# A change to a kernel

A Trainium2 kernel in raw Bass. Each change is traced through the code before it is run; then its result is given, and at the end why.

## The inputs

From the reference program:

~~~python
D_MODEL = 1024
BATCH = 1
SEQ = 256
DEPTH = 2
D_FF = 2816
FFN_HALF = 0.5
DN_HEAD_DIM = 128
DN_HEADS = D_MODEL // 128
DN_WIDTH = DN_HEADS * DN_HEAD_DIM
DN_CONV = 4
DN_CHUNK = 64
SB_HEAD_DIM = 128
SB_HEADS = D_MODEL // 128
SB_WIDTH = SB_HEADS * SB_HEAD_DIM
SB_BLOCK = 128
IN_SIZES = (3 * DN_WIDTH, DN_WIDTH, DN_HEADS, DN_HEADS, SB_WIDTH, SB_WIDTH, SB_WIDTH, D_MODEL, D_MODEL)
N_IN = 4 * DN_WIDTH + 2 * DN_HEADS + 3 * SB_WIDTH + 2 * D_MODEL
RMS_EPS = 1e-6
L2_EPS = 1e-6
HEAD_DIM = 64
MLA_HEADS = 6
MLA_NOPE = 64
MLA_ROPE = 32
MLA_V = 64
MLA_Q_RANK = 256
MLA_KV_RANK = 128
ROPE_THETA = 10000.0
MLA_Q_BLOCK = 128
MOBA_HEADS = 6
MOBA_BLOCK = 256
MOBA_TOPK = 3
MOBA_Q_CHUNK = 32
DIL_PATTERNS = ((128, 1), (512, 4), (2048, 16))
DIL_GROUP_HEADS = 4
DIL_HEADS = DIL_GROUP_HEADS * len(DIL_PATTERNS)
N_ALIBI = DIL_HEADS + MOBA_HEADS
N_BRANCHES = 3
NORM_EPS = 1e-6
NEG_INF = -1e30
MLA_IN = MLA_Q_RANK + MLA_KV_RANK + MLA_ROPE
MLA_OUT = MLA_HEADS * MLA_V
def setup_inputs(seed=0):
    out = dict(first_inputs(seed))
    for name, value in second_inputs(seed + 1).items():
        if name != "x":
            out[name + "_2"] = value
    return out
def setup_inputs(seed=0):
    import zlib
    import numpy as np
    out = dict(_drawn_inputs(seed))
    spreads = {}
    factors = {'ffn1_norm_2': 8.0,
     'mix_norm_2': 8.0,
     'q_norm_2': 8.0,
     'kv_norm_2': 8.0,
     'ffn2_norm_2': 8.0,
     'final_norm_2': 5.171}
    for name, (base, spread) in spreads.items():
        noise = np.random.default_rng([zlib.crc32(name.encode()), seed]).standard_normal(out[name].shape)
        drawn = base * np.exp(spread * noise) if base else spread * noise
        out[name] = jnp.asarray(drawn.astype(out[name].dtype))
    for name, factor in factors.items():
        out[name] = (out[name] * factor).astype(out[name].dtype)
    return out
~~~

## The kernel

This version passes the check below. Parts that the changes do not touch are left out, as marked.

~~~python
from contextlib import ExitStack
import numpy as np
import concourse.bass as bass
from concourse import mybir
F32 = mybir.dt.float32
F32R = mybir.dt.float32r
ACT = mybir.ActivationFunctionType
ALU = mybir.AluOpType
AX = mybir.AxisListType
ds = bass.ds
P = 128
D = 1024
# ... lines 13 to 23 left out
HEADS = 8
# ... lines 25 to 51 left out
    at, where = 0, {}
# ... lines 53 to 115 left out
        self.base, self.loads, self.items, self.before = base, list(loads), items, before
# ... lines 117 to 154 left out
def build(nc, a, consts_dram, out_dram):
    where = const_table()[1]
    ncol = max(b for _, b in where.values())
    with ExitStack() as ctx:
        top = [(nc.sbuf_base + 63) // 64 * 64]
        def put(name, shape, dt=F32, at=None):
            here = top[0] if at is None else at
            t = nc.alloc_sbuf_tensor_at(name, [P] + shape, dt, offset=here)
            size = 4 * int(np.prod(shape))
            if at is None:
                top[0] = (here + size + 63) // 64 * 64
            assert here + size <= nc.sbuf_usable_end, (name, here + size, nc.sbuf_usable_end)
            return t
# ... lines 168 to 189 left out
        beyond = shared + 94208
# ... lines 191 to 207 left out
        C = {k: consts[:, lo:hi] for k, (lo, hi) in where.items()}
        ident, ones = C["ident"], C["ones"]
        bank = [ctx.enter_context(nc.psum_tensor(f"bank{b}", [P, 512], F32)) for b in range(8)]
        pair = [b[:, :].rearrange("p (c t) -> p c t", c=2) for b in bank]
        def sem(name):
            return ctx.enter_context(nc.semaphore(name))
# ... lines 214 to 273 left out
        b4 = [b[:, :].rearrange("p (h n) -> p h n", h=4) for b in bank]
        def tok(c):
            return slice(P * c, P * c + P)
        def bc(ap, n):
            return ap.unsqueeze(2).to_broadcast([P, ap.shape[1], n])
        def over(ap, n):
            return ap.unsqueeze(1).to_broadcast([P, n, ap.shape[1]])
        def rows(w):
            return w.rearrange("(k p) n -> p k n", p=P)
        def cols(w, at, n=256):
# ... lines 284 to 313 left out
        def split_lo(dve, p, j):
            slot, kind = j % RING, p.items[j][0]
            dve.wait_ge(s_hi, p.base + (j + 1))
            dve.tensor_tensor(lo_of(kind, slot), as_loaded(kind, slot),
                              hi_of(kind, slot).bitcast(F32), ALU.subtract).then_inc(s_lo, 1)
        def split_lo_half(dve, p, j, h, done):
# ... lines 320 to 322 left out
            dve.tensor_tensor(w_lo[slot][:, s], raw[slot][:, s], w_hi[slot][:, s].bitcast(F32),
                              ALU.subtract).then_inc(done, 1)
# ... lines 325 to 381 left out
        def bring_gain(sp, p, row):
            sp.lower_val(row.offset * 4)
            sp.wait_ge(s_lo, p.raw_freed(0))
            sp.dma_start(gain[:, :], row.partition_broadcast(P)).then_inc(s_gain, 16)
        def update_dve(dve, q, c, order, done, scale):
# ... lines 387 to 391 left out
            dve.scalar_tensor_tensor(out=x[:, t, half(n)], in0=bank[2 * t + n][:, :], scalar=scale,
                                     in1=x[:, t, half(n)], op0=ALU.mult, op1=ALU.add).then_inc(s_x, 1)
# ... lines 394 to 398 left out
        def gain_dve(dve, q, c, order):
# ... lines 400 to 402 left out
            dve.tensor_tensor(xg[:, c, :], x[:, t, half(n)], gain[:, half(n)], ALU.mult).then_inc(s_xg, 1)
        def first_gain_dve(dve, c):
            t, n = BY_HALVES[c]
            dve.wait_ge(s_xT, c + 1)
            dve.tensor_tensor(b4[2 * t + n], b4[2 * t + n], bc(C["first_gain"][:, 4 * n:4 * n + 4], P),
                              ALU.mult).then_inc(s_x0, 1)
        def low_dve(dve, q, c, order):
            src, hi, lo = turned_x(order, c)
            dve.wait_ge(s_xhi, 4 * q + (c + 1))
            dve.tensor_tensor(lo, src, hi.bitcast(F32), ALU.subtract).then_inc(s_xlo, 1)
# ... lines 413 to 441 left out
        def keep_warm(pe, b, n):
            for i in range(n):
                pe.matmul(b4[b], zeros[:, :], over(zeros[:, :], 4), start=(i == 0), stop=(i == n - 1))
# ... lines 445 to 483 left out
        def first_ffn_dve(dve, p, update):
            def low(h, ready, count, done):
                dve.wait_ge(ready, count)
                dve.tensor_tensor(first_rows(w_lo, h), first_rows(raw, h), first_rows(w_hi, h).bitcast(F32),
                                  ALU.subtract).then_inc(done, 1)
            def second_item(h, ready, count, done):
                s = slice(1024 * h, 1024 * h + 1024)
                dve.wait_ge(ready, count)
                dve.tensor_tensor(w_lo[1][:, s], raw[1][:, s], w_hi[1][:, s].bitcast(F32), ALU.subtract).then_inc(done, 1)
            def low_block(k):
                s = slice(512 * k, 512 * k + 512)
                dve.wait_ge(s_first_hi, k + 1)
                dve.tensor_tensor(w_lo[0][:, s], raw[0][:, s], w_hi[0][:, s].bitcast(F32),
                                  ALU.subtract).then_inc(s_first_lo, 1)
# ... lines 498 to 559 left out
        def from_mixer_dve(dve, q, p, update):
# ... lines 561 to 565 left out
            dve.tensor_tensor(first_rows(w_lo, 0), first_rows(raw, 0), first_rows(w_hi, 0).bitcast(F32),
                              ALU.subtract).then_inc(s_late_lo, 1)
# ... lines 568 to 588 left out
        def turn_vecs_pe(pe):
            pe.wait_ge(s_gains, 16 * n_gains)
            for b in range(4):
                n = ROWS1 if b < 2 else ROWS2
                mm = pe.transpose(bank[7][:, P * b:P * b + n], vrows[0:n, b, :], ident[0:n, 0:n])
            mm.then_inc(s_vT, 1)
        def vecs_dve(dve):
            dve.wait_ge(s_vT, 1)
            for b in range(4):
                n = ROWS1 if b < 2 else ROWS2
                ins = dve.tensor_copy(vecs[b // 2][:, b % 2, 0:n], bank[7][:, P * b:P * b + n])
            ins.then_inc(s_vecs, 1)
            dve.wait_ge(s_rest, 16 * n_rest)
            dve.tensor_copy(ident_r[:, :], ident)
# ... lines 603 to 608 stand in the diff
            act.wait_ge(s_x, 4 * q + (c + 1))
            act.activation(squared[:, t, half(n)], x[:, t, half(n)], ACT.Square,
                           accum_out=squares[:, c:c + 1]).then_inc(s_sq, 1)
            act.drain()
        def token_root_act(act, q, t):
            act.wait_ge(s_base, NT * (q // 3) + (t + 1))
            act.activation(root[:, t:t + 1], squares[:, 2 * t + 1:2 * t + 2], ACT.Sqrt, bias=mean_square[:, t:t + 1],
                           scale=1.0 / D).then_inc(s_root, 1)
        def to_mixer_act(act, q, p, high_of_rows):
# ... lines 618 to 634 left out
        def mean_square_dve(dve, q, t):
            dve.wait_ge(s_sq, mixers(q) + (2 * t + 1))
            dve.tensor_scalar(mean_square[:, t:t + 1], squares[:, 2 * t:2 * t + 1], 1.0 / D, EPS, ALU.mult,
                              ALU.add).then_inc(s_base, 1)
        def scaled_gain_dve(dve, q, t):
# ... lines 640 to 644 left out
            for n in range(2):
                dve.scalar_tensor_tensor(out=xg[:, 2 * t + n, :], in0=x[:, t, half(n)], scalar=rstd[:, t:t + 1],
                                         in1=gain[:, half(n)], op0=ALU.mult, op1=ALU.mult).then_inc(s_xg, 1)
# ... lines 648 to 746 left out
        def ffn_pe(pe, p, q, f):
            early, rows_first, h0 = f == 0, by_rows(f), turned_before(f)
            in_halves = early or behind_mixer(q)
# ... lines 750 to 925 left out
        def third_sum_pool(pool, gate_w, gate_at, up_w, up_at):
# ... lines 927 to 931 left out
            pool.dma_start(at[:, :, 0, :], cols(gate_w, (u + 1) * 256 + gate_at)[:, lower, :],
                           accum_op=ALU.add).then_inc(s_third, 16)
            pool.dma_start(at[:, :, 1, :], cols(up_w, (u + 1) * 256 + up_at)[:, lower, :],
                           accum_op=ALU.add).then_inc(s_third, 16)
# ... lines 936 to 1039 left out
        def ffn_dve(dve, p, q, f):
            h0 = turned_before(f)
            def lo(kind, u):
# ... lines 1043 to 1048 left out
                dve.tensor_tensor(w_lo[p.slots[j]][:, :], src[:, :], w_hi[p.slots[j]][:, :].bitcast(F32),
                                  ALU.subtract).then_inc(s_lo, 1)
            def hide(u, t, up, gate):
                dve.wait_ge(s_gact, gate_done(f, u, t))
                dve.scalar_tensor_tensor(out=hidden[u % 2][:, t, :], in0=up, scalar=rstd[:, t:t + 1], in1=gate,
                                         op0=ALU.mult, op1=ALU.mult).then_inc(s_hid[t], 1)
            def hide_from_bank(u, t):
                hide(u, t, bank[gate_bank(u) + t][:, 256:512], gate_act[:, t, :])
            def lo_hidden_rows(t):
                dve.wait_ge(s_hhi, h0 + UNITS + t)
                dve.tensor_tensor(hid_lo[0][:, :, tok(t)], pair[6][:, :, tok(t)], hid_hi[0][:, :, tok(t)].bitcast(F32),
                                  ALU.subtract).then_inc(s_hlo, 1)
            def lo_hidden(u):
                par = u % 2
                dve.wait_ge(s_hhi, h0 + u + 1)
                dve.tensor_tensor(hid_lo[par][:, :, :], pair[6 + par], hid_hi[par][:, :, :].bitcast(F32),
                                  ALU.subtract).then_inc(s_hlo, 1)
# ... lines 1066 to 1069 left out
            def sum_t1(u):
# ... lines 1071 to 1075 left out
                dve.tensor_tensor(t14[:, :], b12[:, :], raw[p.raws[j]][:, :], ALU.add).then_inc(s_sums, 1)
            def sum_t2(u):
# ... lines 1078 to 1081 left out
                dve.tensor_tensor(t2[:, :], b22[:, :], t14[:, :], ALU.add).then_inc(s_sums, 1)
            def sum_t3(u):
                dve.tensor_tensor(b12[:, :], b22[:, :], b12[:, :], ALU.add).then_inc(s_sums, 1)
            def sum_t4(u):
# ... lines 1086 to 1088 left out
                dve.tensor_tensor(t14[:, :], t2[:, :], raw[p.raws[j]][:, :], ALU.add).then_inc(s_sums, 1)
# ... lines 1090 to 1093 left out
            def mixed_lo(i):
                dve.wait_ge(s_xsumhi, mixed_count(f, i))
                dve.tensor_tensor(mix_lo[i][:, :, :], mixed[i][:, :, :], mix_hi[i][:, :, :].bitcast(F32),
                                  ALU.subtract).then_inc(s_xsumlo, 1)
            def first_ones():
                x21 = p1[:, :].rearrange("p (k t) -> p k t", k=4)
                dve.wait_ge(s_xcopy, f + 1)
                mix(0, b4[3], x21, ALU.subtract)
                mix(2, x21, b4[0], ALU.subtract)
# ... lines 1103 to 1109 left out
                mix(1, mixed[0][:, :, :], b4[0], ALU.add)
# ... lines 1111 to 1113 left out
                mix(3, mixed[1][:, :, :], b4[1], ALU.subtract)
# ... lines 1115 to 1155 left out
            def two(u):
# ... lines 1157 to 1165 left out
                dve.tensor_tensor(u2[:, :], bank[4][:, :], p1[:, :], ALU.subtract).then_inc(s_outs, 1)
# ... lines 1167 to 1169 left out
                dve.tensor_tensor(u2[:, :], u2[:, :], bank[5][:, :], ALU.subtract).then_inc(s_outs, 1)
                lo("g0", u + 2)
                used("t3", u)
                dve.tensor_tensor(u3[:, :], bank[4][:, :], p1[:, :], ALU.subtract).then_inc(s_outs, 1)
                dve.wait_ge(s_copied, count(COPIES, f, u, "p5"))
                dve.wait_ge(s_outs, count(OUTS, f, u, "u3"))
                dve.tensor_tensor(p5[:, :], u3[:, :], p5[:, :], ALU.subtract).then_inc(s_outs, 1)
                used("t4", u)
                dve.tensor_tensor(u3[:, :], bank[5][:, :], u3[:, :], ALU.subtract).then_inc(s_outs, 1)
# ... lines 1179 to 1192 left out
        def out_pe(pe, p, j0, ready, count, sizes, second=None):
            first = [sum(sizes[:i]) for i in range(len(sizes))]
            last = len(sizes) - 1
            def part(i, kk, t, n):
# ... lines 1197 to 1204 left out
            for i in range(last - 1):
                item(i)
                for kk in range(sizes[i]):
                    for t in range(NT):
                        for n in range(2):
                            mm = part(i, kk, t, n)
# ... lines 1211 to 1213 left out
            def finish(pe, c, order):
                t, n = order[c]
                for i in (last - 1, last):
                    if c == 0:
                        item(i)
                    for kk in range(sizes[i]):
                        mm = part(i, kk, t, n)
# ... lines 1221 to 1227 left out
        kqT = put("dn_kqT", [2, HEADS, T], at=shared)
        kT, qT = kqT[:, 0, :, :], kqT[:, 1, :, :]
        vT = put("dn_vT", [HEADS, T], at=shared + 16384)
        sq_ = put("sb_qT", [HEADS, T], at=shared + 24576)
        sk_ = put("sb_kT", [HEADS, T], at=shared + 32768)
        sv = put("sb_v", [NT, D], at=shared + 40960)
        zs = put("dn_z", [NT, D], at=shared + 40960)
        zs_first = put("dn_z_first", [NT, 512], at=consts_at + 4 * where["causal"][0])
        gate_b = put("gate_b", [NT, D], at=shared + 49152)
        gate_a = put("gate_a", [NT, D], at=shared)
        conv_acc = [put(f"conv_acc{r}", [2, T], at=shared + 53248 + 2048 * r) for r in range(2)]
        sb_sq = put("sb_squares", [4, P], at=shared + 51200)
        sb_tok = [put(f"sb_tokens{r}", [NT, 256], at=shared + 49152 + 4096 * r) for r in range(2)]
        Mi = put("l_t", [NT, HEADS, P], at=shared + 57344)
        At = put("attn_t", [NT, HEADS, P], at=shared + 65536)
# ... lines 1243 to 1252 stand in the diff
        Ed = put("diag_blocks", [32, 32], at=early)
        Xd = put("diag_inverse", [32, 32], at=early + 4096)
        outer = put("outer", [32 * 32], at=early + 8192)
        XdT = put("diag_inverse_t", [32, 32], at=early + 8192)
        Ti = put("inv", [NT, HEADS, 64], at=early)
        Ui = put("inv_t", [NT, HEADS, P], at=early + 4096)
        w0 = put("w0", [HEADS, P], at=shared + 57344)
        st1 = put("state1", [HEADS, P], at=shared + 61440)
        coupled = qT[:, :, 0:P]
        w1 = qT[:, :, 0:P]
        o_sq = [put(f"o_sq{c}", [HEADS, P], at=shared + 16384 + 4096 * c) for c in range(NT)]
# ... lines 1264 to 1266 left out
        soft_hi = put("soft_hi", [2, 384], F32R, at=beyond + 8832)
        soft_lo = put("soft_lo", [2, 384], F32R, at=beyond)
        tri_r = put("neg_tri_r", [P], F32R, at=beyond + 11904)
        all_r = put("neg_ones_r", [P], F32R, at=beyond + 12416)
        small_at = shared + 89088
        small = {}
        for name, n in (("u", 16), ("absu", 16), ("softp", 16), ("graw", 8), ("gcum", 8), ("key", 8),
                        ("lnss", 8), ("ninv", 8), ("negc", 8), ("kend", 8), ("ssk", 8), ("ssq", 8), ("sso", 8),
                        ("rso", 8), ("alog_e", 8), ("egc", 8)):
            small[name] = put("sm_" + name, [2, n], at=small_at)
# ... lines 1277 to 1284 left out
        l_dram = nc.dram_tensor("l_t_scratch", [P, NT * HEADS, P], F32, kind="Internal").ap()
        t_dram = nc.dram_tensor("inv_scratch", [P, NT * HEADS, 64], F32, kind="Internal").ap()
        u_dram = nc.dram_tensor("inv_t_scratch", [P, NT * HEADS, P], F32, kind="Internal").ap()
        s_read = sem("proj_read_act")
        s_readv = sem("proj_read_dve")
        s_tap = sem("conv_first_tap")
        s_conv = sem("conv_done")
        s_silu = sem("conv_silu")
        s_kqt = sem("kq_turned")
        s_ksq = sem("kq_squares")
        s_kss = sem("kq_sums")
        s_sm_d = sem("gates_dve")
# ... lines 1297 to 1303 stand in the diff
        s_egb = sem("row_decays")
        s_kkq = sem("kk_kq")
        s_la = sem("l_and_attention")
        s_qd = sem("q_decayed")
        s_vt = sem("v_turned")
        s_r = sem("rhs_ready")
        s_zero = sem("scratch_zeroed")
        s_ld = sem("l_stored")
        s_blk = sem("blocks_loaded")
        s_solve = sem("blocks_solved")
# ... lines 1314 to 1390 left out
        def bring_phase(sp, p, parts, before=None):
# ... lines 1392 to 1429 left out
        def store_l(sp, l, G):
            sp.wait_ge(s_la, l * 4 + (2 * G + 2))
            g = slice(4 * G, 4 * G + 4)
# ... lines 1433 to 1524 left out
        def turn_kq_pe(pe, l, n):
# ... lines 1526 to 1529 left out
                pe.wait_ge(s_ksq, l * 8 + n - 1)
            for c in range(NT):
                for h in range(2):
                    mm = pe.transpose(b4[KQ_BANK[n % 2]][:, 2 * c + h, :], src[:, 2 * i + h, tok(c)], ident)
            mm.then_inc(s_kqt, 1)
        def turn_ba_pe(pe, l):
            wait_read(pe, l, BA0)
            for c in range(NT):
                mm = pe.transpose(bank[6][:, 64 + 32 * c:96 + 32 * c], ba_rows[0:32, tok(c)], ident[0:32, 0:32])
            mm.then_inc(s_bat, 1)
# ... lines 1540 to 1555 stand in the diff
            G, c = p // 2, p % 2
            pe.wait_ge(s_silu, l * 12 + (6 if G == 0 else 8))
            if p == 1:
                pe.wait_ge(s_ksq, l * 8 + 8)
            else:
                pe.wait_ge(s_la, l * 4 + (0, 0, 1, 3)[p])
            for h in range(4):
                mm = pe.matmul(key_products(p, h // 2)[:, h % 2], kT[:, 4 * G + h, tok(c)], kqT[:, :, 4 * G + h, tok(c)],
                               start=True, stop=True)
            mm.then_inc(s_kkq, 1)
        def turn_v_pe(pe, l, i):
# ... lines 1567 to 1569 left out
            else:
                pe.wait_ge(s_sm_d, l * 3 + 3)
            for h in range(2):
                for c in range(NT):
                    mm = pe.transpose(b4[6][:, 2 * h + c, :], vT[:, 2 * i + h, tok(c)], ident)
            mm.then_inc(s_vt, 1)
        def turn_sb_pe(pe, l, n):
# ... lines 1577 to 1581 left out
            for h in range(2):
                for t in range(NT):
                    mm = pe.transpose(b4[5][:, 2 * h + t, :], sb_tok[n % 2][:, t, P * h:P * h + P], ident)
# ... lines 1585 to 1587 left out
        def stick_scores_pe(pe, l, r):
# ... lines 1589 to 1593 left out
            for i in range(2):
# ... lines 1595 to 1597 left out
                pe.matmul(b[:, :].rearrange("p (a n) -> p a n", a=4)[:, 0:3:2, :], ident_r[:, :],
                          over(neg_r[:, :], 2), start=True, stop=False, skip_group_check=True)
# ... lines 1600 to 1621 left out
        def small_blocks(b, m):
            return bank[b][:, :].rearrange("p (c h n) -> p c h n", c=512 // (HEADS * m), h=HEADS)
        def delta_pe(pe, l, step):
            a0, d0 = l * 5, l * 4
            every = [(c, h) for c in range(NT) for h in range(HEADS)]
            def eight(banks, lhs, rhs, start=True, stop=True):
                for h in range(HEADS):
                    mm = pe.matmul(b4[banks[h // 4]][:, h % 4, :], lhs(h), rhs(h), start=start, stop=stop)
# ... lines 1630 to 1677 left out
            if step == 8:
# ... lines 1679 to 1681 left out
                for h in range(HEADS):
                    o = b4[(3, 4)[h // 4]][:, h % 4, :]
# ... lines 1684 to 1686 left out
            if step == 11:
                for g in range(2):
                    pe.wait_ge(s_on, l * 2 + (g + 1))
                    for h in range(4 * g, 4 * g + 4):
                        for c in range(NT):
                            mm = pe.transpose(b4[(6, 7, 2, 3)[h // 2]][:, 2 * (h % 2) + c, :],
                                              (zs_first if h < 4 else zs)[:, c, P * h:P * h + P], ident)
# ... lines 1694 to 1727 left out
        def mixer1_act(act, pm, po, q, l):
# ... lines 1729 to 1740 left out
            for j, (kind, arg) in enumerate(pm.items):
# ... lines 1742 to 1784 left out
                elif kind in ("sbq", "sbk"):
# ... lines 1786 to 1788 left out
                    act.activation(sb_sq[:, :, :], b4[bank1(j)], ACT.Square).then_inc(s_sbsq, 1)
# ... lines 1790 to 1815 left out
                if j == LEVEL0 + 9:
                    act.wait_ge(s_oss, l + 1)
                    act.activation(small["sso"][:, :, :], small["rso"][:, :, :], ACT.Sqrt).then_inc(s_oroot, 1)
            out1_act(act, po, l)
        def kq_squares_act(act, l, n):
# ... lines 1821 to 1825 left out
            act.activation(kq_sq[:, :, :], b4[KQ_BANK[n % 2]], ACT.Square).then_inc(s_ksq, 1)
        def delta_gates_act(act, l):
            act.wait_ge(s_sm_d, l * 3 + 1)
# ... lines 1829 to 1837 left out
        def delta_decays_act(act, l):
            act.wait_ge(s_sm_d, l * 3 + 3)
            act.activation(small["egc"][:, :, :], small["gcum"][:, :, :], ACT.Exp)
            act.activation(small["kend"][:, :, :], small["kend"][:, :, :], ACT.Exp).then_inc(s_sm_a, 1)
# ... lines 1842 to 1846 left out
        def row_decays_act(act, l, G):
            act.wait_ge(s_dm, l * 4 + (2 * G + 2))
            if G:
                act.wait_ge(s_qd, l * 2 + 1)
            act.activation(egb[:, :, :], b4[2], ACT.Exp).then_inc(s_egb, 1)
# ... lines 1852 to 1876 left out
        def delta_act(act, l, step):
            def wait_pe(n):
                act.wait_ge(s_dnp, l * 9 + n)
            def copy(dst, banks, done):
                for i in range(2):
                    ins = act.activation(dst[:, 4 * i:4 * i + 4, :], b4[banks[i]], ACT.Copy)
# ... lines 1883 to 1905 left out
            if step == 8:
                wait_pe(OUT)
                for c in range(NT):
                    for g in range(2):
                        act.activation(o_sq[c][:, 4 * g:4 * g + 4, :], b4[((2, 5), (3, 4))[c][g]],
                                       ACT.Square).then_inc(s_osq, 1)
        def out1_act(act, po, l):
            def merged_hi(n):
                for t in range(NT):
                    act.wait_ge(s_mt, l * 4 + (2 * n + t + 1))
                    act.activation(xn_hi[:, 4 * n:4 * n + 4, tok(t)], b4[4 + 2 * n + t], ACT.Copy).then_inc(s_mhi, 1)
# ... lines 1917 to 1924 left out
        def mixer1_dve(dve, pm, po, q, l):
            dve.wait_ge(s_rest, 16 * n_rest)
            for j, (kind, arg) in enumerate(pm.items):
# ... lines 1928 to 1960 left out
                if kind == "b" and arg[1]:
# ... lines 1962 to 1964 left out
                    for t in range(NT):
# ... lines 1966 to 1969 left out
                        dve.tensor_tensor(gate_b[:, t, part_b], bank[t][:, :], gate_b[:, t, part_b],
                                          ALU.mult).then_inc(s_readv, 1)
# ... lines 1972 to 1986 left out
        def conv_dve(dve, l, j):
# ... lines 1988 to 1990 left out
            for back in range(1, 4):
                for c in range(2):
                    ins = dve.scalar_tensor_tensor(
                        out=acc[:, c, back:T], in0=src[:, c, 0:T - back], scalar=conv_weight(l, i, back, c),
                        in1=acc[:, c, back:T], op0=ALU.mult, op1=ALU.add)
# ... lines 1996 to 1998 left out
        def kq_sums_dve(dve, l, n):
            dst = small[("ssk", "ssq")[n // 4]][:, :, 2 * (n % 4):2 * (n % 4) + 2]
            dve.wait_ge(s_ksq, l * 8 + (n + 1))
            dve.tensor_reduce(dst, kq_sq[:, :, :].rearrange("p (c h) n -> p c h n", c=NT), AX.X,
                              ALU.add).then_inc(s_kss, 1)
        def delta_gates_dve(dve, l, j):
            if j == 6:
                ba, turned_ba = small["absu"], bank[6][:, 64:128].rearrange("p (c a h) -> p c a h", c=2, a=2)
                dve.wait_ge(s_bat, l + 1)
                dve.tensor_copy(ba[:, :, :], turned_ba[:, :, 1, :])
                dve.drain()
                dve.tensor_tensor(ba[:, :, :], turned_ba[:, :, 0, :], ba[:, :, :], ALU.add)
                dve.drain()
                dve.tensor_scalar(small["u"][:, :, 0:HEADS], ba[:, :, 0:HEADS], -1.0, None, ALU.mult)
                dve.tensor_tensor(small["u"][:, :, HEADS:2 * HEADS], ba[:, :, HEADS:2 * HEADS],
                                  dta[:, 0, l:l + 1, :].to_broadcast([P, 2, HEADS]), ALU.add).then_inc(s_sm_d, 1)
            if j == 8:
                dve.wait_ge(s_sm_a, l * 2 + 1)
                dve.scalar_tensor_tensor(out=small["softp"][:, :, :], in0=small["u"][:, :, :], scalar=0.0,
# ... lines 2018 to 2030 stand in the diff
                dve.wait_ge(s_sm_p, l + 1)
                dve.tensor_copy(small["gcum"][:, :, :], bank[6][:, 0:16].rearrange("p (c h) -> p c h", c=2))
                dve.drain()
                dve.tensor_tensor(small["key"][:, :, :], small["gcum"][:, :, :], small["lnss"][:, :, :], ALU.add)
# ... lines 2035 to 2040 stand in the diff
        def logs_dve(dve, l, p):
            G, c = p // 2, p % 2
            dve.wait_ge(s_gb, l * 4 + (p + 1))
            if p >= 2:
                dve.wait_ge(s_la, l * 4 + (p - 1))
            for h in range(4):
                ins = dve.scalar_tensor_tensor(out=De[p % 2][:, h, :], in0=b4[2][:, h, :],
                                               scalar=small["key"][:, c, 4 * G + h:4 * G + h + 1], in1=C["decay_mask"],
                                               op0=ALU.subtract, op1=ALU.add)
            ins.then_inc(s_dm, 1)
        def l_and_attention_dve(dve, l, p):
            G, c = p // 2, p % 2
            dve.wait_ge(s_De, l * 4 + (p + 1))
            dve.wait_ge(s_kkq, l * 4 + (p + 1))
            for i in range(2):
                o, h, d = key_products(p, i), slice(4 * G + 2 * i, 4 * G + 2 * i + 2), De[p % 2][:, 2 * i:2 * i + 2, :]
                dve.tensor_tensor(Mi[:, c, h, :], o[:, :, 0, :], d, ALU.mult)
                ins = dve.tensor_tensor(At[:, c, h, :], o[:, :, 1, :], d, ALU.mult)
            ins.then_inc(s_la, 1)
        def rhs_dve(dve, l, i):
            dve.wait_ge(s_vt, l * 4 + (i + 1))
            for h in range(2):
                n = 2 * i + h
                ins = dve.tensor_tensor(vT[:, n, :].rearrange("p (c n) -> p c n", c=NT), b4[6][:, 2 * h:2 * h + 2, :],
                                        bc(small["ninv"][:, :, n], P), ALU.mult)
            ins.then_inc(s_r, 1)
        def sb_sums_dve(dve, l, n):
            dve.wait_ge(s_sbsq, l * 8 + (n + 1))
            dve.tensor_reduce(sb_ss[:, :], sb_sq[:, :, :], AX.X, ALU.add).then_inc(s_sbss, 1)
        def sb_scale_dve(dve, l, j, n):
# ... lines 2071 to 2075 left out
            dve.tensor_tensor(sb_tok[n % 2][:, :, :].rearrange("p t (h n) -> p (t h) n", h=2), b4[bank1(j)],
                              bc(sb_rn[:, :], P), ALU.mult).then_inc(s_readv, 1)
        def sb_ready_dve(dve, l, n):
# ... lines 2079 to 2082 left out
            dve.tensor_scalar(dst, pair[5], vecs[0][:, l, col:col + 1], float(P) ** 0.5 if is_k else 1.0, ALU.mult,
                              ALU.mult).then_inc(s_sbr, 1)
        def stick_softplus_dve(dve, l, r):
            dve.wait_ge(s_ln, l * 4 + (r + 1))
            for i in range(2):
                w = sticks[r % 2][:, i, :]
                dve.scalar_tensor_tensor(out=w, in0=stick_bank(r, i)[:, 0:384], scalar=0.0, in1=w,
                                         op0=ALU.max, op1=ALU.add).then_inc(s_sp, 1)
        def stick_halves_dve(dve, l, r):
            dve.wait_ge(s_sphi, l * 4 + (r + 1))
            dve.tensor_tensor(soft_lo[:, :, :], sticks[r % 2][:, :, :], soft_hi[:, :, :].bitcast(F32),
                              ALU.subtract).then_inc(s_splo, 1)
        def stick_out_dve(dve, l, r):
            for i in range(2):
                h = 2 * r + i
                dve.wait_ge(s_obhi, l * 8 + (h + 1))
                dve.tensor_tensor(ob_lo[:, h, :], stick_bank(r, i)[:, 0:256], ob_hi[:, h, :].bitcast(F32),
                                  ALU.subtract).then_inc(s_oblo, 1)
        def delta_dve(dve, l, step):
            def wait_pe(n):
                dve.wait_ge(s_dnp, l * 9 + n)
            if step == 1:
                wait_pe(L5B)
                out = small_blocks(5, 32)
                dve.tensor_scalar(Ti[32:64, :, :, 0:32], out[32:64], -1.0, None, ALU.mult)
                dve.tensor_scalar(Ui[0:32, :, :, 32:64], out[0:32], -1.0, None, ALU.mult)
                dve.tensor_scalar(Ui[64:96, :, :, 96:128], out[64:96], -1.0, None, ALU.mult).then_inc(s_dnd, 1)
            if step == 2:
                dve.wait_ge(s_ksq, l * 8 + 4)
                dve.wait_ge(s_sm_a, l * 2 + 2)
                dve.tensor_tensor(k_tokens[:, :, :], k_tokens[:, :, :], bc(small["kend"][:, 0, :], P),
                                  ALU.mult).then_inc(s_dnd, 1)
            if step == 3:
                wait_pe(L6B)
                for c in range(NT):
                    ins = dve.tensor_scalar(Ui[0:64, c, :, 64:128], small_blocks(3 + c, 64)[0:64, 0], -1.0, None,
                                            ALU.mult)
                ins.then_inc(s_dnd, 1)
            if step == 6:
                wait_pe(KS)
                for h in range(HEADS):
                    r1 = vT[:, h, tok(1)]
                    ins = dve.scalar_tensor_tensor(out=r1, in0=b4[(3, 4)[h // 4]][:, h % 4, :],
                                                   scalar=small["negc"][:, 1, h:h + 1], in1=r1,
                                                   op0=ALU.mult, op1=ALU.add)
                ins.then_inc(s_dnd, 1)
            if step == 8:
                dve.wait_ge(s_osq, l * 4 + 4)
                dve.tensor_scalar(small["rso"][:, :, :], small["ssq"][:, :, :], P * EPS, P * EPS * EPS, ALU.mult, ALU.add)
                for c in range(NT):
                    dve.tensor_reduce(small["sso"][:, c, :], o_sq[c][:, :, :], AX.X, ALU.add)
                dve.drain()
                dve.scalar_tensor_tensor(out=small["rso"][:, :, :], in0=small["sso"][:, :, :], scalar=1.0 / P,
                                         in1=small["rso"][:, :, :], op0=ALU.mult, op1=ALU.add).then_inc(s_oss, 1)
            if step == 9:
                dve.wait_ge(s_oroot, l + 1)
                dve.reciprocal(small["rso"][:, :, :], small["sso"][:, :, :])
                dve.drain()
                wait_read(dve, l, Z[1])
                for g in range(2):
                    for h in range(4 * g, 4 * g + 4):
                        for c in range(NT):
                            o = b4[((2, 5), (3, 4))[c][h // 4]][:, h % 4, :]
                            z = (zs_first if h < 4 else zs)[:, c, P * h:P * h + P]
                            ins = dve.scalar_tensor_tensor(out=z, in0=o, scalar=small["rso"][:, c, h:h + 1], in1=z,
                                                           op0=ALU.mult, op1=ALU.mult)
                    ins.then_inc(s_on, 1)
            if step == 11:
                out_gain = vecs[0][:, l, V_DN_OUT:V_DN_OUT + 1]
                for i in range(4):
                    dve.wait_ge(s_oat, l * 2 + (i // 2 + 1))
                    src, s = pair[(6, 7, 2, 3)[i]], slice(2 * i, 2 * i + 2)
                    dve.tensor_scalar(oa_hi[:, s, :], src, out_gain, None, ALU.mult)
                    dve.drain()
                    dve.scalar_tensor_tensor(out=oa_lo[:, s, :], in0=src, scalar=out_gain,
                                             in1=oa_hi[:, s, :].bitcast(F32), op0=ALU.mult,
                                             op1=ALU.subtract).then_inc(s_oalo, 1)
        def out1_dve(dve, pm, po, l):
            def merged(n, t):
# ... lines 2162 to 2165 left out
                dve.tensor_tensor(gate_a[:, t, half(n)], bank[4 + 2 * n + t][:, :], gate_a[:, t, half(n)], ALU.mult)
                dve.drain()
                dve.tensor_tensor(gate_b[:, t, half(n)], gate_a[:, t, half(n)], gate_b[:, t, half(n)],
                                  ALU.add).then_inc(s_mg, 1)
            def merged_lo(n):
                for t in range(NT):
                    dve.wait_ge(s_mhi, l * 4 + (2 * n + t + 1))
                    s = slice(4 * n, 4 * n + 4)
                    dve.tensor_tensor(xn_lo[:, s, tok(t)], b4[4 + 2 * n + t], xn_hi[:, s, tok(t)].bitcast(F32),
                                      ALU.subtract).then_inc(s_mlo, 1)
# ... lines 2176 to 2181 left out
            split_lo(dve, po, 4)
            merged(1, 0)
            merged(1, 1)
            split_lo(dve, po, 5)
            split_lo(dve, po, 6)
            merged_lo(1)
            split_lo(dve, po, 7)
            split_lo(dve, po, 8)
            def update(dve, q, c, order):
# ... lines 2191 to 2205 stand in the diff
                qd = qT[:, 4 * G:4 * G + 4, tok(1)]
                pool.tensor_tensor(qd, qd, egb[:, :, :], ALU.mult).then_inc(s_qd, 1)
            solve_pool(pool, l)
        def solve_pool(pool, l):
            n = 64
            flat = Xd[0:n, :, :].rearrange("p i c -> p (i c)")
            pool.wait_ge(s_gb, l * 4 + 4)
            pool.drain()
            pool.memset(flat, 0.0)
# ... lines 2215 to 2218 left out
            for j in range(31):
# ... lines 2220 to 2222 left out
                pool.tensor_tensor(t, Ed[0:n, j, j + 1:32].unsqueeze(2).to_broadcast([n, m, k]),
                                   Xd[0:n, j, 0:k].unsqueeze(1).to_broadcast([n, m, k]), ALU.mult)
                pool.drain()
                ins = pool.tensor_tensor(below, below, t, ALU.subtract)
# ... lines 2227 to 2243 left out
        S = put("scores", [3, 384], at=shared + 79872)
# ... lines 2245 to 2254 left out
        lsq_hi = put("latent_sq_hi", [2, T], F32R, at=beyond)
        lsq_lo = put("latent_sq_lo", [2, T], F32R, at=beyond + 2048)
# ... lines 2257 to 2261 left out
        part = [put(f"part{i}", [512], at=shared + 55296 + 2048 * i) for i in range(6)]
# ... lines 2263 to 2423 left out
        def transposes_pe(pe, l, n):
            pe.wait_ge(s_D, l * 16 + (n + 1))
            pe.transpose(turned_tile(8), S[:, 2, 2 * P:3 * P], ident).then_inc(s_E8, 1)
# ... lines 2427 to 2475 left out
        def out_lo_dve(dve, l, n):
# ... lines 2477 to 2479 left out
            dve.tensor_tensor(lo[:, i, :], bank[7][:, 0:T], hi[:, i, :].bitcast(F32), ALU.subtract).then_inc(s_L, 1)
# ... lines 2481 to 2511 left out
        def mixer2_pe(pe, pm, po, q, l):
            first_tokens(pe, pm, q)
            for j, (kind, _) in enumerate(MIX2):
# ... lines 2515 to 2557 left out
                if j == CKV + 2:
                    pe.wait_ge(s_lsqlo, l + 1)
                    pe.matmul(pair[5], ones_r[:, :], lsq_hi[:, :, :], start=True, stop=False)
                    pe.matmul(pair[5], ones_r[:, :], lsq_lo[:, :, :], start=False, stop=True).then_inc(s_lss, 1)
# ... lines 2562 to 2706 left out
        def mixer2_dve(dve, pm, po, q, l):
            for j, (kind, _) in enumerate(MIX2):
# ... lines 2709 to 2743 left out
                if j == CKV + 4:
                    dve.wait_ge(s_lhi, l + 1)
                    dve.tensor_tensor(c_lo[:, :, :], latent[:, :, :], c_hi[:, :, :].bitcast(F32),
                                      ALU.subtract).then_inc(s_llo, 1)
            return out2_dve(dve, po, l)
        def latent_squares_dve(dve, l):
# ... lines 2750 to 2754 left out
            dve.tensor_tensor(lsq_lo[:, :, :], lsq[:, 1:3, :], lsq_hi[:, :, :].bitcast(F32),
                              ALU.subtract).then_inc(s_lsqlo, 1)
# ... lines 2757 to 2773 left out
        def key_copies_dve(dve, l):
            dve.wait_ge(s_upr, l * 8 + 6)
            dve.tensor_copy(km[64:96, :, :], kr[64:96, :].unsqueeze(1).to_broadcast([32, 6, T])).then_inc(s_rope, 1)
# ... lines 2777 to 2816 left out
        def out2_act(act, po, l):
            def merged_hi(n):
                for t in range(NT):
                    act.wait_ge(s2_mt, l * 4 + (2 * n + t + 1))
                    act.activation(xn_hi[:, 4 * n:4 * n + 4, tok(t)], b4[TURNED_BANK[n] + t], ACT.Copy).then_inc(s2_mhi, 1)
# ... lines 2822 to 2830 left out
        def out2_dve(dve, po, l):
# ... lines 2832 to 2841 left out
            def merged(n, t):
# ... lines 2843 to 2851 left out
                dve.tensor_tensor(merged2[:, t, half(n)], part[3 * t][:, :], part[3 * t + 2][:, :],
                                  ALU.add).then_inc(s2_mg, 1)
            def merged_lo(n):
                for t in range(NT):
                    dve.wait_ge(s2_mhi, l * 4 + (2 * n + t + 1))
                    s = slice(4 * n, 4 * n + 4)
                    dve.tensor_tensor(xn_lo[:, s, tok(t)], b4[TURNED_BANK[n] + t], xn_hi[:, s, tok(t)].bitcast(F32),
                                      ALU.subtract).then_inc(s2_mlo, 1)
# ... lines 2860 to 2979 left out
        def _(dve):
# ... lines 2981 to 3015 left out
            dve.tensor_scalar(xg[:, 1, :], xg[:, 1, :], rstd[:, 0:1], None, ALU.mult).then_inc(s_y, 1)
# ... lines 3017 to 3019 left out
            dve.scalar_tensor_tensor(out=xg[:, 3, :], in0=x[:, 1, half(1)], scalar=rstd[:, 1:2], in1=gain[:, half(1)],
                                     op0=ALU.mult, op1=ALU.mult).then_inc(s_y, 1)
# ... lines 3022 to 3041 left out
~~~

## The check

Each version is built for the chip and then run in the instruction-level simulator with its race detector on. The run must end, and the outputs must be finite and agree with the reference within bounds. A version can fail by a data race, a semaphore race, a deadlock, NaN or inf, wrong values, a read of memory that it has not written, or a refusal by the build. The simulator fills memory that was never written with NaN and refuses most reads of bytes that still belong to an earlier tile.

## Change 1, to the kernel above

~~~diff
--- before.py
+++ after.py
@@ -603,6 +603,7 @@
             dve.tensor_copy(tri_r[:, :], C["neg_tri"])
             dve.tensor_copy(all_r[:, :], C["neg_ones"])
             dve.tensor_copy(ones_r[:, :], ones)
+            dve.tensor_tensor(pick[:, :], ident[:, 0:16], ident[:, 32:48], ALU.add)
             dve.tensor_copy(neg_r[:, :], C["sb_neg"]).then_inc(s_masks, 1)
         def chunk_square_act(act, q, c):
             t, n = BY_ROWS[c]
@@ -1243,10 +1244,8 @@
         early = shared + 73728
         De = [put(f"decay{r}", [4, P], at=early + 2048 * r) for r in range(2)]
         egb = put("decay_rows", [4, P], at=early + 4096)
-        gt_hi = [put(f"log_rows{r}_hi", [4, P], F32R, at=early + 6144 + 2048 * r) for r in range(2)]
-        gt_lo = [put(f"log_rows{r}_lo", [4, P], F32R, at=beyond + 2048 * r) for r in range(2)]
-        graw_hi = put("sm_graw_hi", [2, 8], F32R, at=beyond + 4096)
-        graw_lo = put("sm_graw_lo", [2, 8], F32R, at=beyond + 4160)
+        log_rows = put("log_rows", [P], F32R, at=early + 6144)
+        pick = put("pick_row", [16], F32R, at=beyond + 4096)
         ones_r = put("ones_r", [P], F32R, at=beyond + 4224)
         k_tokens = put("dn_k_tokens", [HEADS, P], at=beyond + 4736)
         kq_sq = put("kq_squares", [4, P], at=early + 10240)
@@ -1297,7 +1296,8 @@
         s_sm_a = sem("gates_act")
         s_sm_p = sem("gates_pe")
         s_bat = sem("ba_turned")
-        s_gt = sem("log_rows")
+        s_rowsclear = sem("log_rows_cleared")
+        s_rows = sem("log_rows")
         s_gb = sem("rows_spread")
         s_dm = sem("decay_logs")
         s_De = sem("decays")
@@ -1540,16 +1540,22 @@
         def delta_gates_pe(pe, l):
             pe.wait_ge(s_sm_d, l * 3 + 2)
             g = small["graw"][:, :, :]
+            pe.matmul(bank[6][0:16, 128:256], g.rearrange("p c h -> p (c h)"), C["triu"], start=True, stop=True)
             pe.matmul(bank[6][:, 0:16], C["triu"], g, start=True, stop=True)
             pe.matmul(bank[6][:, 16:32], ones, g, start=True, stop=True).then_inc(s_sm_p, 1)
         def spread_pe(pe, l, p):
-            pe.wait_ge(s_gt, l * 4 + (p + 1))
+            if p == 0:
+                pe.wait_ge(s_rows, l + 1)
             if p:
                 pe.wait_ge(s_dm, l * 4 + p)
             if p == 2:
                 pe.wait_ge(s_egb, l * 2 + 1)
-            pe.matmul(b4[2], ones_r[:, :], gt_hi[p % 2][:, :, :], start=True, stop=False)
-            pe.matmul(b4[2], ones_r[:, :], gt_lo[p % 2][:, :, :], start=False, stop=True).then_inc(s_gb, 1)
+            G, c = p // 2, p % 2
+            for h in range(4):
+                row = 8 * c + 4 * G + h
+                mm = pe.matmul(b4[2][:, h, :], pick[0:48, row:row + 1].to_broadcast([48, P]), log_rows[0:48, :],
+                               start=True, stop=True)
+            mm.then_inc(s_gb, 1)
         def key_products(p, i):
             return bank[(5, 7)[i] if p == 1 else 3 + i][:, :].rearrange("p (h a n) -> p h a n", h=2, a=2)
         def products_pe(pe, l, p):
@@ -2018,13 +2024,8 @@
                                          in1=small["absu"][:, :, :], op0=ALU.max, op1=ALU.add)
                 dve.drain()
                 dve.scalar_tensor_tensor(out=small["graw"][:, :, :], in0=small["softp"][:, :, HEADS:2 * HEADS],
-                                         scalar=-1.0, in1=small["alog_e"][:, 0:1, :].to_broadcast([P, 2, HEADS]),
-                                         op0=ALU.mult, op1=ALU.mult)
-                dve.drain()
-                dve.tensor_copy(graw_hi[:, :, :], small["graw"][:, :, :])
-                dve.drain()
-                dve.tensor_tensor(graw_lo[:, :, :], small["graw"][:, :, :], graw_hi[:, :, :].bitcast(F32),
-                                  ALU.subtract).then_inc(s_sm_d, 1)
+                                               scalar=-1.0, in1=small["alog_e"][:, 0:1, :].to_broadcast([P, 2, HEADS]),
+                                               op0=ALU.mult, op1=ALU.mult).then_inc(s_sm_d, 1)
                 dve.tensor_tensor(small["lnss"][:, :, :], small["ninv"][:, :, :], small["softp"][:, :, 0:HEADS],
                                   ALU.add)
             if j == 10:
@@ -2035,6 +2036,11 @@
                 dve.drain()
                 dve.tensor_tensor(small["kend"][:, :, :], bank[6][:, 16:32].rearrange("p (c h) -> p c h", c=2),
                                   small["key"][:, :, :], ALU.subtract).then_inc(s_sm_d, 1)
+                dve.wait_ge(s_rowsclear, l + 1)
+                dve.tensor_copy(log_rows[0:16, :], bank[6][0:16, 128:256])
+                dve.drain()
+                dve.tensor_tensor(log_rows[32:48, :], bank[6][0:16, 128:256], log_rows[0:16, :].bitcast(F32),
+                                  ALU.subtract).then_inc(s_rows, 1)
             if j == 14:
                 dve.wait_ge(s_sm_a, l * 2 + 2)
                 dve.tensor_scalar(small["negc"][:, :, :], small["egc"][:, :, :], -1.0, None, ALU.mult)
@@ -2191,15 +2197,8 @@
                 update_dve(dve, q, c, order, po.base + (len(OUT1) + START), 1.0)
             return update
         def mixer1_pool(pool, l):
-            for p in range(4):
-                G, c = p // 2, p % 2
-                pool.wait_ge(s_sm_d, l * 3 + 2)
-                if p >= 2:
-                    pool.wait_ge(s_gb, l * 4 + (p - 1))
-                for part, g in ((gt_hi, graw_hi), (gt_lo, graw_lo)):
-                    ins = pool.tensor_tensor(part[p % 2][:, :, :], over(C["triu"], 4),
-                                             bc(g[:, c, 4 * G:4 * G + 4].bitcast(F32), P), ALU.mult)
-                ins.then_inc(s_gt, 1)
+            pool.wait_ge(s_sm_d, l * 3 + 2)
+            pool.memset(log_rows[0:64, :].bitcast(F32), 0.0).then_inc(s_rowsclear, 1)
             for G in range(2):
                 pool.wait_ge(s_egb, l * 2 + (G + 1))
                 pool.wait_ge(s_kkq, l * 4 + (2 * G + 2))
~~~

### Trace

1. The hunks, in the diff's order.
- `vecs_dve`: adds `pick = ident[:, 0:16] + ident[:, 32:48]` before the `neg_r` copy that carries `s_masks`.
- Buffers: `gt_hi`, `gt_lo`, `graw_hi` and `graw_lo` go. `log_rows` (512 bytes at `early + 6144`) and `pick` (64 bytes at `beyond + 4096`) arrive.
- Semaphores: `s_gt` becomes `s_rowsclear` and `s_rows`.
- `delta_gates_pe`: a new matmul into `bank[6][0:16, 128:256]`.
- `spread_pe`: four one-shot matmuls with K=48 into `b4[2]`; only p=0 waits on `s_rows`.
- DVE j==8: the split of graw goes, and `s_sm_d` moves onto graw itself.
- DVE j==10: a wait, a copy and a subtract into `log_rows`.
- Pool: the loop of products becomes one memset.

2. `pick` values. Row r below 16 has its one at column r; row 32+r has its one at column r through `ident[:, 32:48]`. Over rows 0 to 47, column `row` therefore selects partitions `row` and `32+row`. Rows 16 to 31 of `pick` are zero, and `log_rows` there is zero from the memset of `0:64`, so no NaN is multiplied. All three accesses start at partition 0.

3. Arithmetic. The new gate matmul has lhsT `g` flattened to [128, 16] and rhs `triu` [128, 128], so out[r, t] is the sum over p of g[p, r]·triu[p, t]. The old pair computed ones.T @ (triu·g), the same sum spread over all partitions. Flattening `p (c h)` gives r = 8c+h; the spread uses `row = 8 * c + 4 * G + h`. For p=0 rows are 0..3, for p=1 they are 8..11, for p=2 they are 4..7, for p=3 they are 12..15. The columns of `b4[2][:, h, :]` match what `logs_dve` reads. The high part plus the residual restores the sum as the old halves did.

4. PSUM flags. Does the new `start=True` in bank 6 spoil a group? The Trainium skill's PSUM page says that `first_mm` clears bits, not data, over the bank and quadrants. The three gate matmuls are all start and stop, so nothing accumulates across them. The four spreads in bank 2 are likewise one-shot at disjoint columns. Closed.

5. Engine legality. The output [16, 128] fp32 lies in one bank. DVE reads one PSUM tensor and one SBUF tensor, both from partition 0, and writes partition 32, a quadrant start. Pool touches only SBUF. The stationary operand has step 0 and count 128 in the free dimension; its partitions come from dim 0 alone. The Trainium skill does not say that a zero step there is refused. The zeros reach an F32R buffer through `bitcast(F32)`; zero has the same bits either way. A builder objection to either cannot be read from the code.

6. Space and aliasing. `log_rows` covers `early + 6144` to `early + 6656`, inside the former `gt_hi` range. It overlaps `Xd` (`early + 4096` to `+8192`) and `Ui`. `solve_pool` waits for `s_gb` at 4l+4, which is after all four spreads, before its memset of `Xd`. Pool's new memset uses the same `s_sm_d` 3l+2 gate as the removed writes. `pick` must survive both layers where `graw_hi` was transient: `soft_lo` ends at `beyond + 3072`, `lsq_lo` ends at `beyond + 4096`, and `ones_r` starts at `beyond + 4224`. No printed buffer covers `pick`. Lines 1264-1266 and 2257-2261 are left out.

7. `pick` readiness. PE's first spread waits for `s_rows`, incremented on the DVE queue after `vecs_dve`. The skill states that VectorE is strict FIFO, and the `s_masks` increment follows the write too.

8. Semaphore counts. Pool increments `s_rowsclear` once per layer and DVE waits l+1. DVE increments `s_rows` once per layer and PE waits l+1. `s_sm_d` keeps three per layer: j==6, graw at j==8, kend at j==10. For l=1, 5 and 6 are reached in order. The second increment now sits on graw's last write, before `lnss`, which is DVE's own input and is not read by the gate matmul.

9. `log_rows` ordering. Pool memset, `s_rowsclear`, DVE copy to 0:16, drain, subtract to 32:48, `s_rows`, PE. In layer 1 the memset follows Pool's layer-0 `solve_pool`, which waited for the layer-0 spreads. Spreads p=1..3 need no new wait, since `log_rows` is constant in the layer; `b4[2]` reuse keeps its `s_dm` and `s_egb` waits.

10. Hang. Does PE now block DVE? Spread p=0 formerly depended on DVE j==8, now on j==10. DVE j==10 waits for `s_sm_p`, from `delta_gates_pe`, which waits only on j==8. Pool's memset needs j==8 as well. A cycle would need PE to issue spread 0 before work that DVE, directly or not, must wait for to get through j==10, such as `delta_gates_pe` or a projection. `logs_dve`, its consumer, needs `key` from j==10, so it stands no earlier on DVE. PE's call order in `mixer1_pe` is left out, so this is not closed outright.

11. Bank 6 after kend. The third `s_sm_d` sits on kend, and the new reads of `bank[6][0:16, 128:256]` come after it. `turn_v_pe` for i=0 waits `s_sm_d, l * 3 + 3` and writes `b4[6]`, where h=0, c=1 is columns 128:256. That wait alone no longer covers the last DVE read. Had PE issued `turn_v_pe` 0 before spread 0, the two would conflict. If spread 0 stands first in PE's stream, its `s_rows` wait blocks the queue until the subtract has finished, and the write is ordered.

12. The call order again. `products_pe` needs `s_silu` at 6 or 8 of the layer's 12, so the eight k/q convolutions precede the four v ones. The first v transpose therefore needs a ninth convolution and its silu, while spread 0 depends only on gates finished at j==10 and formerly at j==8. That makes spread 0 first the likelier order, though the deciding calls and lines 1567-1569 are left out.

13. Weighing. Values and counts close on the printed lines. The riskiest access is DVE's late read of bank 6, closed by `pe.wait_ge(s_rows, l + 1)` when spread 0 precedes the v transposes. The residual risks are a race there first, then a hang from spread 0 placed too early, then a refusal of the F32R operands. The forecast is a pass, with moderate confidence.

Verdict before the run: it passes the check (chance of passing: 62 in 100).

### Result

The version passed the check.

## Why change 1 passed

A near version failed with a data race:

~~~text
PsumBankConflict: PSUM bank conflict (core 0): DVE READ(bank6) and the earlier PE WRITE(bank6) both use PSUM bank 6, partitions 0-31, and nothing orders them: the earlier instruction is PE instruction #1431 and engine DVE is only synchronized with PE instructions through #1430.
Prior Instruction I-2992 :  PE Matmult out=[dt.float32@bank6_set+128:[[512, 16], [1, 128]]] in=[dt.float32@consts_50_set+264:[[3336, 128], [1, 128]], dt.float32@sm_graw_153_set:[[16, 128], [1, 16]]] start_tensor_calc=True stop_tensor_calc=True tile_size=(128, 32) tile_position=(0, 0)  update:S[log_rows_pe]++1
[cut]
~~~

From that version to this one:

~~~diff
--- before.py
+++ after.py
@@ -1297,7 +1297,6 @@
         s_sm_p = sem("gates_pe")
         s_bat = sem("ba_turned")
-        s_rows = sem("log_rows_pe")
         s_rowsclear = sem("log_rows_cleared")
-        s_rowslo = sem("log_rows")
+        s_rows = sem("log_rows")
         s_gb = sem("rows_spread")
         s_dm = sem("decay_logs")
@@ -1542,11 +1541,10 @@
             pe.wait_ge(s_sm_d, l * 3 + 2)
             g = small["graw"][:, :, :]
+            pe.matmul(bank[6][0:16, 128:256], g.rearrange("p c h -> p (c h)"), C["triu"], start=True, stop=True)
             pe.matmul(bank[6][:, 0:16], C["triu"], g, start=True, stop=True)
             pe.matmul(bank[6][:, 16:32], ones, g, start=True, stop=True).then_inc(s_sm_p, 1)
-            pe.matmul(bank[6][0:16, 128:256], g.rearrange("p c h -> p (c h)"), C["triu"], start=True,
-                      stop=True).then_inc(s_rows, 1)
         def spread_pe(pe, l, p):
             if p == 0:
-                pe.wait_ge(s_rowslo, l + 1)
+                pe.wait_ge(s_rows, l + 1)
             if p:
                 pe.wait_ge(s_dm, l * 4 + p)
@@ -2039,10 +2037,9 @@
                 dve.tensor_tensor(small["kend"][:, :, :], bank[6][:, 16:32].rearrange("p (c h) -> p c h", c=2),
                                   small["key"][:, :, :], ALU.subtract).then_inc(s_sm_d, 1)
-                dve.wait_ge(s_rows, l + 1)
                 dve.wait_ge(s_rowsclear, l + 1)
                 dve.tensor_copy(log_rows[0:16, :], bank[6][0:16, 128:256])
                 dve.drain()
                 dve.tensor_tensor(log_rows[32:48, :], bank[6][0:16, 128:256], log_rows[0:16, :].bitcast(F32),
-                                  ALU.subtract).then_inc(s_rowslo, 1)
+                                  ALU.subtract).then_inc(s_rows, 1)
             if j == 14:
                 dve.wait_ge(s_sm_a, l * 2 + 2)
~~~

The place most open to breakage is bank 6, where the gate matmuls write and DVE reads in the same partitions 0-31. In this version `pe.matmul(bank[6][0:16, 128:256], ...)` is issued first of three, and the third carries `.then_inc(s_sm_p, 1)`. TensorE matmuls complete in program order (the Trainium skill's PSUM page), so `dve.wait_ge(s_sm_p, l + 1)` before the `gcum` copy covers all three writes.

The near version issued that matmul last, after the `s_sm_p` increment, with its own `s_rows` increment. DVE waited for `s_rows` only later, before the `log_rows` copy. Its reads of bank 6 for `gcum` and `kend` could therefore meet the matmul still writing. The message names PE Matmult I-2992, the `+128` output updating `log_rows_pe`, as PE instruction #1431, with DVE synchronized only through #1430, likely the `ones` matmul with `s_sm_p`. The DVE instruction is cut; it is likely the `gcum` copy. The columns differ, but the rule, given by both the message and the PSUM page, goes by bank and partitions.

On a chip. No chip run of this version is shown, and a pass in the simulator leaves that open.

The trace in hindsight. The forecast was right, but no step gave the deciding reason: that the new matmul precedes the one carrying `s_sm_p`. Step 4 examined bank 6 only for flags; step 11 only for the later transposes.

No step makes a claim that the printed code refutes. Step 11 is right that the `s_sm_d` wait alone no longer covers DVE's last read of bank 6. Step 8 is only loose in calling `lnss` "DVE's own input": the instruction there writes it, and DVE reads it later for `key`.

Steps 10 and 12 rested on PE calls left out, step 12 partly on a guess; step 6 on unseen buffers. The pass settles, for the simulator, the placement of spread 0, the bank 6 transposes, and acceptance of the zero step and F32R operands.

To carry over. When a matmul is added to a PSUM bank that another engine reads in the same partitions, check for each such read that the matmul is issued before the one whose increment that read waits for, or that another wait orders the two, even when the columns differ.
